# A change to a kernel

A Trainium2 kernel in Tile. Each change is traced through the code before it is run; then its result is given, and at the end why.

## The inputs

From the reference program:

~~~python
D_MODEL = 1024
BATCH = 1
SEQ = 256
DEPTH = 2
N_HEADS = 8
N_KV_HEADS = 2
HEAD_DIM = 64
Q_PER_KV = N_HEADS // N_KV_HEADS
ATTN_WIDTH = N_HEADS * HEAD_DIM
KV_WIDTH = N_KV_HEADS * HEAD_DIM
N_BRANCH = 3
CMP_LEN = 32
CMP_STRIDE = 16
CMP_HIDDEN = 128
SEL_LEN = 64
SEL_TOPK = 16
N_LOCAL_SEL = 2
WINDOW = 512
Q_BLOCK = 64
CONV_WIDTH = D_MODEL // 2
CONV_KERNEL = 31
MIX_WIDTH = ATTN_WIDTH + CONV_WIDTH
IN_WIDTH = ATTN_WIDTH + 6 * KV_WIDTH + N_HEADS * N_BRANCH + 2 * CONV_WIDTH
ROPE_THETA = 500000.0
ROPE_DIM = HEAD_DIM // 4
D_FF = 7 * D_MODEL // 2
N_EXPERTS = 8
TOP_K = 2
MOE_BLOCK = 128
EPS = 1e-6
kernel_name = "hybrid_nsa_conformer_moe"
_drawn_inputs = setup_inputs
def setup_inputs(seed: int = 0) -> dict:
    key = jax.random.key(seed)
    keys = list(jax.random.split(key, 32))
    def nrm(i, shape, scale):
        return scale * jax.random.normal(keys[i], shape, jnp.float32)
    n_dense = (DEPTH + 1) // 2
    n_moe = DEPTH // 2
    x = nrm(0, (BATCH, SEQ, D_MODEL), 1.0)
    offsets = jax.random.randint(keys[1], (BATCH, 1), 0, 2048, dtype=jnp.int32)
    positions = offsets + jnp.arange(SEQ, dtype=jnp.int32)[None, :]
    return {
        "x": x,
        "positions": positions,
        "attn_norm_g": 1.0 + nrm(2, (DEPTH, D_MODEL), 0.02),
        "ffn_norm_g": 1.0 + nrm(3, (DEPTH, D_MODEL), 0.02),
        "w_in": nrm(4, (DEPTH, D_MODEL, IN_WIDTH), D_MODEL ** -0.5),
        "w_out": nrm(5, (DEPTH, MIX_WIDTH, D_MODEL), MIX_WIDTH ** -0.5),
        "q_norm_g": 1.0 + nrm(6, (DEPTH, HEAD_DIM), 0.02),
        "k_norm_g": 1.0 + nrm(7, (DEPTH, N_BRANCH, HEAD_DIM), 0.02),
        "cmp_pos_k": nrm(8, (DEPTH, CMP_LEN, HEAD_DIM), 0.1),
        "cmp_w1_k": nrm(9, (DEPTH, CMP_LEN * HEAD_DIM, CMP_HIDDEN), (CMP_LEN * HEAD_DIM) ** -0.5),
        "cmp_w2_k": nrm(10, (DEPTH, CMP_HIDDEN, HEAD_DIM), CMP_HIDDEN ** -0.5),
        "cmp_pos_v": nrm(11, (DEPTH, CMP_LEN, HEAD_DIM), 0.1),
        "cmp_w1_v": nrm(12, (DEPTH, CMP_LEN * HEAD_DIM, CMP_HIDDEN), (CMP_LEN * HEAD_DIM) ** -0.5),
        "cmp_w2_v": nrm(13, (DEPTH, CMP_HIDDEN, HEAD_DIM), CMP_HIDDEN ** -0.5),
        "conv_w": nrm(14, (DEPTH, CONV_KERNEL, CONV_WIDTH), CONV_KERNEL ** -0.5),
        "conv_b": nrm(15, (DEPTH, CONV_WIDTH), 0.02),
        "conv_ln_g": 1.0 + nrm(16, (DEPTH, CONV_WIDTH), 0.02),
        "conv_ln_b": nrm(17, (DEPTH, CONV_WIDTH), 0.02),
        "ffn_w_gate": nrm(18, (n_dense, D_MODEL, D_FF), D_MODEL ** -0.5),
        "ffn_w_up": nrm(19, (n_dense, D_MODEL, D_FF), D_MODEL ** -0.5),
        "ffn_w_down": nrm(20, (n_dense, D_FF, D_MODEL), D_FF ** -0.5),
        "moe_router": nrm(21, (n_moe, D_MODEL, N_EXPERTS), D_MODEL ** -0.5),
        "moe_w_gate": nrm(22, (n_moe, N_EXPERTS, D_MODEL, D_FF), D_MODEL ** -0.5),
        "moe_w_up": nrm(23, (n_moe, N_EXPERTS, D_MODEL, D_FF), D_MODEL ** -0.5),
        "moe_w_down": nrm(24, (n_moe, N_EXPERTS, D_FF, D_MODEL), D_FF ** -0.5),
    }
def setup_inputs(seed=0):
    import zlib
    import numpy as np
    out = dict(_drawn_inputs(seed))
    spreads = {}
    factors = {'q_norm_g': 5.735, 'k_norm_g': 4.23, 'cmp_pos_k': 7.492, 'conv_ln_b': 3.154}
    for name, (base, spread) in spreads.items():
        noise = np.random.default_rng([zlib.crc32(name.encode()), seed]).standard_normal(out[name].shape)
        drawn = base * np.exp(spread * noise) if base else spread * noise
        out[name] = jnp.asarray(drawn.astype(out[name].dtype))
    for name, factor in factors.items():
        out[name] = (out[name] * factor).astype(out[name].dtype)
    return out
~~~

## The kernel

This version passes the check below. Parts that the changes do not touch are left out, as marked.

~~~python
import math
from contextlib import ExitStack
import numpy as np
import concourse.bass as bass
import concourse.tile as tile
from concourse import mybir
from concourse.bass import ds
from concourse._compat import with_exitstack
F32 = mybir.dt.float32
F32R = mybir.dt.float32r
I32 = mybir.dt.int32
BF16 = mybir.dt.bfloat16
# ... lines 13 to 16 left out
P = 128
D = 1024
S = 256
NB = 2
DK = 8
HEADS = 8
KV = 2
G = 4
HD = 64
NCMP = 15
CMP_LEN = 32
CONV_K = 31
FF = 3584
NE = 8
# ... lines 31 to 33 left out
INV_FREQ = (np.float32(500000.0) ** (np.float32(-2.0) * np.arange(8, dtype=np.float32)
                                     / np.float32(16.0))).astype(np.float32)
TWO_PI_HI = 6.28125
TWO_PI_MID = 1.93500518798828125e-3
TWO_PI_LO = 3.0199159819e-7
MAGIC = 12582912.0
TINY = 1.1754943508222875e-38
# ... lines 41 to 53 stand in the diff
def trunk(ctx: ExitStack, tc: tile.TileContext, x, positions, attn_norm_g, ffn_norm_g, w_in, w_out,
          q_norm_g, k_norm_g, cmp_pos_k, cmp_w1_k, cmp_w2_k, cmp_pos_v, cmp_w1_v, cmp_w2_v,
          conv_w, conv_b, conv_ln_g, conv_ln_b, ffn_w_gate, ffn_w_up, ffn_w_down,
          moe_router, moe_w_gate, moe_w_up, moe_w_down, out):
    nc = tc.nc
    DEPTH = w_in.shape[0]
    const = ctx.enter_context(tc.tile_pool(name="const", bufs=1))
    par = ctx.enter_context(tc.tile_pool(name="par", bufs=1))
    rawp = ctx.enter_context(tc.tile_pool(name="rawp", bufs=RAW))
    wp = ctx.enter_context(tc.tile_pool(name="wp", bufs=WB))
    keep = ctx.enter_context(tc.tile_pool(name="keep", bufs=1))
    act2 = ctx.enter_context(tc.tile_pool(name="act2", bufs=2))
    nsm = ctx.enter_context(tc.tile_pool(name="nsm", bufs=2))
# ... lines 67 to 73 left out
    def bank_b(name="mb"):
        return pb.tile([P, 512], F32, name=name, tag="mb")
    def acc_bank(name="acc"):
        return pacc.tile([P, 2, 512], F32, name=name, tag="acc")
    def w_rows(w, k0, nk, c0, ncol):
        return w[k0 * P:(k0 + nk) * P, c0:c0 + ncol].rearrange("(k p) c -> p k c", p=P)
    def in_items(layer):
        w = w_in[layer]
        its = [(w_rows(w, 0, DK, 512, 256), DK, 256)]
        def conv_in(pair):
# ... lines 84 to 90 stand in the diff
        for w in (wg, wu):
            its += [(w_rows(w, kk * 4, 4, fc * 512, 512), 4, 512) for kk in range(2)]
        return its
    def down_items(wd, fc):
        return [(w_rows(wd, fc * 4 + kk * 2, 2, 0, D), 2, D) for kk in range(2)]
    items = []
    for layer in range(DEPTH):
# ... lines 98 to 104 left out
        for ws in sets:
# ... lines 106 to 111 left out
    class Stream:
        def __init__(self):
            self.raws, self.parts, self.loaded, self.split = {}, [], 0, 0
        def load(self, upto):
            while self.loaded < min(upto, len(items)):
                src, na, nn = items[self.loaded]
# ... lines 118 to 121 left out
        def convert(self, upto):
            while self.split < min(upto, 2 * len(items)):
                ri, half = divmod(self.split, 2)
                if half == 0:
                    self.load(ri + RAW)
                _, na, nn = items[ri]
                per = na // 2
                r = self.raws[ri][:, half * per:(half + 1) * per]
                h = wp.tile([P, per, nn], F32R, name="wh", tag="wh")
                lo = wp.tile([P, per, nn], F32R, name="wl", tag="wl")
# ... lines 132 to 137 left out
        def take(self, ahead=WB):
            if not self.parts:
                self.convert(self.split + 1)
            g, h, lo = self.parts.pop(0)
            self.convert(g + ahead)
            return h, lo
        def more(self, n=1):
            self.convert(self.split + n)
        def take_group(self, n):
            return [self.take(WB - j) for j in range(n)]
    stream = Stream()
    side = []
    def run_side(n=1):
        for _ in range(min(n, len(side))):
# ... lines 152 to 184 left out
    ident = const.tile([P, P], F32, name="ident")
    nc.vector.tensor_scalar(ident, jp, 0.0, None, op0=ALU.is_equal)
# ... lines 187 to 195 left out
        nc.vector.tensor_tensor(lo, src, hi.bitcast(F32), op=ALU.subtract)
    def mm3(dst, ah, al, bh, bl, start, stop, skip=False):
        nc.tensor.matmul(dst, ah, bh, start=start, stop=False, skip_group_check=skip)
        nc.tensor.matmul(dst, ah, bl, start=False, stop=False, skip_group_check=skip)
        nc.tensor.matmul(dst, al, bh, start=False, stop=stop, skip_group_check=skip)
# ... lines 201 to 209 left out
    class Norm:
# ... lines 211 to 215 left out
        def scale(self, b):
# ... lines 217 to 225 left out
        def turn(self, b, banks):
            t = self.xn[b] = nsm.tile([P, D], F32, name="xn")
            for n in range(2):
                ns = slice(n * 512, (n + 1) * 512)
                nc.vector.scalar_tensor_tensor(t[:, ns], xt[:, b, ns], self.rs[:, b:b + 1], self.g[:, ns],
                                               op0=ALU.mult, op1=ALU.mult)
            for n in range(2):
                ks, bs = slice(n * 4, n * 4 + 4), slice(b * P, (b + 1) * P)
                transpose_split(t[:, n * 512:(n + 1) * 512], self.hi[:, ks, bs], self.lo[:, ks, bs],
                                banks[n])
    crow, posr, wgt, w2, kg, qg, cw, cw5, posT, wgH, wgL = ({} for _ in range(11))
    later = {}
# ... lines 238 to 264 left out
    def setup_rope():
# ... lines 266 to 268 left out
        def rope_table(n, cols, posi, name):
# ... lines 270 to 284 left out
            cs = const.tile([n, cols, 2, 8], F32, name=name + "cs")
# ... lines 286 to 293 left out
    def setup_masks():
        cmask = const.tile([P, 2, P], F32, name="cmask")
        nc.vector.memset(cmask[:, 0], 0.0)
        nc.vector.tensor_scalar(cmask[:, 1], upper, BIG, None, op0=ALU.mult)
        swapm = const.tile([P, P], F32, name="swapm")
        nc.vector.tensor_tensor(swapm, jp, jp, op=ALU.mult)
        nc.vector.tensor_scalar(swapm, swapm, 4096.0, None, op0=ALU.is_equal)
        cmpm = const.tile([P, NB, 16], F32, name="cmpm")
        nc.vector.tensor_scalar(cmpm, cend, 0.0, BIG, op0=ALU.is_gt, op1=ALU.mult)
# ... lines 303 to 305 left out
        hm = const.tile([P, HEADS], F32, name="hm")
        hm2 = const.tile([P, HEADS], F32, name="hm2")
        nc.vector.tensor_scalar(hm, hq, 0.0, None, op0=ALU.is_ge)
        nc.vector.tensor_scalar(hm2, hq, 16.0, None, op0=ALU.is_lt)
        nc.vector.tensor_tensor(hm, hm, hm2, op=ALU.mult)
        nc.vector.tensor_scalar(ltm, ltm, 0.0, None, op0=ALU.is_gt)
        later.update(cmask=cmask, swapm=swapm, cmpm=cmpm, cvalid=cvalid, hm=hm)
    def setup_q(layer):
        nc.vector.tensor_scalar(qg[layer], qg[layer], -0.125, None, op0=ALU.mult)
    def setup_layer(layer):
        n = str(layer)
        cw[layer] = par.tile([P, 4, 34], F32, name="cw" + n, tag="cw")
        cw5[layer] = par.tile([P, 4, 34], F32, name="cw5" + n, tag="cw5")
# ... lines 319 to 322 left out
        nc.vector.tensor_scalar(cw5[layer], cw[layer], 0.5, None, op0=ALU.mult)
        wgH[layer] = par.tile([P, DK, 24], F32R, name="wgH" + n, tag="wgH")
        wgL[layer] = par.tile([P, DK, 24], F32R, name="wgL" + n, tag="wgL")
# ... lines 326 to 331 left out
        for half in range(2):
# ... lines 333 to 346 left out
    for layer in range(DEPTH):
        phase = ExitStack()
        act = phase.enter_context(tc.tile_pool(name="attn", bufs=1))
        sm = phase.enter_context(tc.tile_pool(name="attn_sm", bufs=2))
        def t2k(shape, name, dtype=F32):
            return sm.tile(shape, dtype, name=name, tag="t2k", bufs=T2)
        if layer == 0:
            load_params(0, t2k, nc.gpsimd)
        hT, hTL = act_pair("hT")
# ... lines 356 to 361 stand in the diff
        stream.more()
        nrm.turn(0, (bank_a, bank_a))
        if layer:
            nrm.scale(1)
        stream.more()
        pq = [bank_b("pq") for _ in range(NB)]
        ws = []
        for k in range(DK):
            ws.append(stream.take(0))
            if k == 3:
                stream.more()
                nrm.turn(1, (bank_a, bank_a))
                stream.more()
# ... lines 375 to 380 stand in the diff
        cos_c, sin_c = later["cmp"]
        qT = act.tile([P, HEADS, S], F32R, name="qT", tag="qT")
        qss = [sm.tile([P, HEADS], F32, name="qss") for _ in range(NB)]
        qn, qst = {}, {}
        def q_square(b):
            sq = t2k([P, HEADS, HD], "qsq")
            nc.scalar.activation(sq.rearrange("p h d -> p (h d)"), pq[b], AF.Square)
            nc.vector.tensor_reduce(qss[b], sq, AX.X, ALU.add)
            rsqrt_mean(qss[b], qss[b], HD)
        def q_rope(b):
            qn[b] = t2k([P, HEADS, HD], "qn")
            nc.vector.tensor_tensor(qn[b], pq[b].rearrange("p (h d) -> p h d", h=HEADS),
                                    qg[layer][:, None, :].to_broadcast([P, HEADS, HD]), op=ALU.mult)
            rope(sm, qn[b], cos_t[:, b], sin_t[:, b])
        def q_split(b):
            for half in range(2):
                hs = slice(half * G, half * G + G)
                v = qn[b][:, hs]
                nc.vector.tensor_tensor(v, v, qss[b][:, hs, None].to_broadcast([P, G, HD]), op=ALU.mult)
                t = qst[b, half] = t2k([P, G, 2, HD], "qst", F32R)
                nc.scalar.copy(t[:, :, 0], v)
            for half in range(2):
                t = qst[b, half]
                nc.vector.tensor_tensor(t[:, :, 1], qn[b][:, half * G:half * G + G], t[:, :, 0].bitcast(F32),
                                        op=ALU.subtract)
        def q_turn(b, half):
            pt = bank_b("pqT").rearrange("p (g t) -> p g t", g=G)
            src = qst[b, half].bitcast(F32)
# ... lines 409 to 424 stand in the diff
        cvg = nsm.tile([P, D], F32, name="cvg", tag="xn").rearrange("p (c t) -> p c t", c=4)
        def glu(pair, pu):
            for c in range(2):
                th = t2k([P, S], "th")
# ... lines 429 to 449 stand in the diff
            nd = NDT[pair]
# ... lines 451 to 499 stand in the diff
        def k_square(b):
            sq = t2k([P, 2, P], "ksq")
            nc.scalar.activation(sq, pkh[b][:, :, 0].rearrange("p s h d -> p s (h d)"), AF.Square)
            nc.vector.tensor_reduce(kss[b], sq.rearrange("p s (h d) -> p (s h) d", h=KV), AX.X, ALU.add)
            rsqrt_mean(kss[b], kss[b], HD)
        def k_rope(b):
            kn = kns[b] = t2k([P, 4, HD], "kn")
            nc.vector.tensor_tensor(kn.rearrange("p (s h) d -> p s h d", s=2), pkh[b][:, :, 0],
                                    kg[layer][:, 1:3, None, :].to_broadcast([P, 2, KV, HD]), op=ALU.mult)
            nc.scalar.copy(v_sb[:, b], pkh[b][:, :, 1].rearrange("p s h d -> p s (h d)"))
            rope(sm, kn, cos_t[:, b], sin_t[:, b])
        def k_split(b):
            kn = kns[b]
            nc.vector.tensor_tensor(kn, kn, kss[b][:, :, None].to_broadcast([P, 4, HD]), op=ALU.mult)
            kn = kn[:, :, None, :].to_broadcast([P, 4, 2, HD])
            t = kst[b] = [t2k([P, 4, 2, HD], "kst", F32R) for _ in range(2)]
            nc.scalar.copy(t[0], kn)
            nc.vector.tensor_tensor(t[1], kn, t[0].bitcast(F32), op=ALU.subtract)
        def k_turn(b, part):
            pt = bank_a("pkT").rearrange("p (a t) -> p a t", a=4)
            src = kst[b][part].bitcast(F32)
# ... lines 521 to 528 stand in the diff
        st = {}
        steps = [(0, h, 2) for h in range(0, HEADS, 2)] + [(1, h, 1) for h in range(HEADS)]
        def scores(i):
            b, h0, hs = steps[i]
            nk = (b + 1) * P
            pss = bank_a("pss").rearrange("p (h s k) -> p h s k", h=hs, s=2)
            sc2 = t2k([P, 512], "sc2").rearrange("p (h s k) -> p h s k", h=hs, s=2)
            nm = sm.tile([P, hs, 2], F32, name="nm", bufs=4)
            for j in range(hs):
                h = h0 + j
                for part in range(2):
                    nc.tensor.matmul(pss[:, j], qT[:, h, b * P:(b + 1) * P], kT[:, part, :, h // G, :nk],
                                     start=(part == 0), stop=(part == 1))
# ... lines 542 to 561 stand in the diff
                kvg["p"] = acc_bank("pkv").rearrange("p a (i t) -> p a i t", i=2)
            p = kvg["p"]
            wh, wl = stream.take()
            for i in range(2):
                cs_ = slice(i * P, (i + 1) * P)
                mm3(p[:, 0, i], wh[:, cs_], wl[:, cs_], hT[:, k], hTL[:, k], k == 0 and i == 0, k == DK - 1,
                    skip=True)
# ... lines 569 to 574 stand in the diff
            kvc = kvg["kvc"] = t2k([P, 2, S], "kvc")
            nc.scalar.copy(kvc, p[:, 0])
            nc.scalar.activation(gT, p[:24, 1, 0], AF.Tanh, scale=0.5)
        def kv_swap():
            nc.tensor.matmul(kvg["p"][:, 0], later["swapm"], kvg["kvc"], start=True, stop=True)
            pgt = kvg["p"][:, 1]
            for b in range(NB):
                nc.tensor.transpose(pgt[:, b, :24], kvg["gT"][:, b * P:(b + 1) * P], ident[:24, :24])
        def blk_part(i):
            for kv in range(KV):
                for half in range(2):
                    src = kvg["kvc"] if kv == half else kvg["p"][:, 0]
                    r = slice(half * 64, half * 64 + 64)
                    nc.vector.tensor_copy(
                        blk[r, i, :, kv * NCMP:(kv + 1) * NCMP],
                        src[r, i, 16 * half:16 * half + 240].rearrange("p (n l) -> p l n", l=16))
            nc.vector.tensor_copy(blk[:, i, :, 30], posT[layer][:, i])
        def gates_out():
            nc.vector.tensor_scalar(gate, kvg["p"][:, 1, :, :24], 1.0, 0.5, op0=ALU.add, op1=ALU.mult)
            for b in range(NB):
                gc = gate[:, b].rearrange("p (h r) -> p h r", r=3)[:, :, 0]
                nc.vector.tensor_scalar(gc, gc, later["cvalid"][:, b:b + 1], None, op0=ALU.mult)
        kcT = act.tile([P, KV, 2, 16], F32R, name="kcT")
        vblk = act.tile([P, HEADS, HD], F32, name="vblk")
        cmp_t = {}
        def cmp_hidden(q):
            if q == 0:
                cmp_t["ph"] = bank_b("ph").rearrange("p (i n) -> p i n", i=2)
            i = q // 2
            for li in range(q % 2 * 8, q % 2 * 8 + 8):
                nc.tensor.matmul(cmp_t["ph"][:, i, :31], w1[i][:, li], blk[:, i, li, :31],
                                 start=(li == 0), stop=(li == 15))
        def cmp_gelu():
            ph = cmp_t["ph"]
# ... lines 609 to 624 left out
        def cmp_heads():
# ... lines 626 to 632 left out
            kc = sm.tile([16, KV, HD], F32, name="kc", bufs=1)
            nc.gpsimd.memset(kc, 0.0)
            nc.vector.tensor_scalar(kc[:NCMP], pkc[:NCMP, :P].rearrange("p (h d) -> p h d", h=KV), 0.5, None,
                                    op0=ALU.mult)
            sq = sm.tile([NCMP, KV, HD], F32, name="kcsq", tag="kcd", bufs=1)
            nc.vector.tensor_tensor(sq, kc[:NCMP], kc[:NCMP], op=ALU.mult)
            ss = sm.tile([NCMP, KV], F32, name="kcss")
            nc.vector.tensor_reduce(ss, sq, AX.X, ALU.add)
            rsqrt_mean(ss, ss, HD)
# ... lines 642 to 648 stand in the diff
            nc.vector.tensor_tensor(kc, kc, ss[:, :, None].to_broadcast([NCMP, KV, HD]), op=ALU.mult)
            nc.vector.tensor_tensor(kc, kc, kg[layer][:NCMP, 0][:, None, :].to_broadcast([NCMP, KV, HD]),
                                    op=ALU.mult)
            rope(sm, kc, cos_c[:, 0], sin_c[:, 0])
            kcd = cmp_t["kcd"] = sm.tile([16, KV, 2, HD], F32, name="kcd", bufs=1)
            nc.vector.tensor_copy(kcd, cmp_t["kc"][:, :, None, :].to_broadcast([16, KV, 2, HD]))
        def cmp_keys():
            pt = bank_b("pkc")[:, :32].rearrange("p (k n) -> p k n", k=KV)
            for kv in range(KV):
                nc.tensor.transpose(pt[:, kv], cmp_t["kcd"][:, kv].rearrange("p c d -> p (c d)"),
# ... lines 659 to 665 stand in the diff
            for c in range(4):
                nc.tensor.transpose(ptp[:, c], pr[:, c * P:(c + 1) * P], ident)
            prT = t2k([P, 4, P], "prT")
            nc.scalar.copy(prT, ptp)
            st[i] = prT
        def values(i):
            b, h0, hs = steps[i]
            if h0 == 0:
                pos[b] = acc_bank("po")
            prT = st.pop(i).rearrange("p (h s c) t -> p h s c t", h=hs, s=2)
            for j in range(hs):
                h = h0 + j
                kv = h // G
                for s in range(2):
                    for c in range(b + 1):
                        nc.tensor.matmul(pos[b][:, s, h * HD:(h + 1) * HD], prT[:, j, s, c],
                                         v_sb[:, c, s, kv * HD:(kv + 1) * HD], start=(c == 0), stop=(c == b))
        cst = {}
        def cmp_scores(b):
            psc = bank_b("psc")[:, :2 * P].rearrange("p (h a n) -> p h a n", h=HEADS, a=2)
# ... lines 686 to 692 stand in the diff
            nc.vector.tensor_tensor(sc, sc, mn[:, :, None].to_broadcast([P, HEADS, 16]), op=ALU.subtract)
            pcm = sm.tile([P, HEADS, 16], F32, name="pcmp")
            nc.scalar.activation(pcm, sc, AF.Exp, scale=-1.0)
            cst[b] = pcm
        def cmp_probs(b):
            pcm = cst[b]
            ptc = bank_b("ptc")
            nc.tensor.transpose(ptc[:, :P], pcm.rearrange("p h n -> p (h n)"), ident)
            pcT = sm.tile([P, P], F32, name="pcT")
            nc.scalar.copy(pcT, ptc[:, :P])
            nc.vector.tensor_reduce(rsum[b][:, :, 0], pcm, AX.X, ALU.add)
            cfc = sm.tile([P, HEADS], F32, name="cfc")
            nc.vector.tensor_scalar(cfc, rsum[b][:, :, 0], TINY, None, op0=ALU.max)
            nc.vector.reciprocal(cfc, cfc)
            nc.vector.tensor_tensor(cfc, cfc, gates[b][:, :, 0], op=ALU.mult)
            cst[b] = pcT, cfc
        def cmp_values(b):
            pcT, cfc = cst.pop(b)
            poc = bank_b("poc")
            nc.tensor.matmul(poc, pcT, vblk.rearrange("p h d -> p (h d)"), start=True, stop=True)
            o2 = t2k([P, HEADS, HD], "o2")
            nc.vector.tensor_tensor(o2, poc.rearrange("p (h d) -> p h d", h=HEADS),
                                    cfc[:, :, None].to_broadcast([P, HEADS, HD]), op=ALU.mult)
            nc.vector.tensor_tensor(ob[b], ob[b], o2, op=ALU.add)
        def join(b):
            cf = sm.tile([P, HEADS, 2], F32, name="cf")
            nc.vector.tensor_scalar(cf, rsum[b][:, :, 1:], TINY, None, op0=ALU.max)
            nc.vector.reciprocal(cf, cf)
            nc.vector.tensor_tensor(cf, cf, gates[b][:, :, 1:], op=ALU.mult)
            for s in range(2):
                o = t2k([P, HEADS, HD], "o2") if s else ob[b]
                nc.vector.tensor_tensor(o, pos[b][:, s].rearrange("p (h d) -> p h d", h=HEADS),
                                        cf[:, :, s:s + 1].to_broadcast([P, HEADS, HD]), op=ALU.mult)
                if s:
                    nc.vector.tensor_tensor(ob[b], ob[b], o, op=ALU.add)
        def turn(b):
# ... lines 729 to 739 stand in the diff
            nc.scalar.activation(mean, pm[:, :S], AF.Copy, scale=1.0 / 512)
            sqv = act.tile([P, 4, S], F32, name="sqv", tag="a4")
            for c in range(0, 4, 2):
                nc.vector.tensor_tensor(cv[:, c:c + 2], cv[:, c:c + 2], mean[:, None, :].to_broadcast([P, 2, S]),
                                        op=ALU.subtract)
                nc.scalar.activation(sqv[:, c:c + 2], cv[:, c:c + 2], AF.Square)
            ln["sq"] = sqv
        def ln_var():
            pv = bank_b("pvar")
            for b in range(NB):
                for c in range(4):
                    nc.tensor.matmul(pv[:, b:b + 1], ln["sq"][:, c, b * P:(b + 1) * P], ones[:, 0:1],
                                     start=(c == 0), stop=(c == 3))
            rv = sm.tile([P, NB], F32, name="rv")
            rsqrt_mean(rv, pv[:, :NB], 512)
            ln["rv"] = rv
        def ln_scale():
            pr = bank_b("prs")
            for b in range(NB):
                nc.tensor.matmul(pr[:, b * P:(b + 1) * P], ln["rv"][:, b:b + 1].to_broadcast([P, P]), ident,
# ... lines 760 to 814 stand in the diff
                nc.vector.tensor_tensor(xt[:, b], xt[:, b], pout[b].rearrange("p n d -> p (n d)"), op=ALU.add)
            manual.close()
            break
        phase = ctx.enter_context(ExitStack())
        act = phase.enter_context(tc.tile_pool(name="mixer", bufs=1))
        mx2 = phase.enter_context(tc.tile_pool(name="mixer2", bufs=2))
        sm = phase.enter_context(tc.tile_pool(name="mixer_sm", bufs=2))
        hT, hTL = act_pair("hF")
        i = layer // 2
        hid = {}
        if layer % 2 == 0:
# ... lines 826 to 836 left out
            def params_in():
                setup_q(layer + 1)
                setup_layer(layer + 1)
                later["rtH"] = par.tile([P, DK, NE], F32R, name="rtH")
                later["rtL"] = par.tile([P, DK, NE], F32R, name="rtL")
                evac_split(later["rtH"], later["rtL"], rt)
            def ffn_in(fc, beside=None):
                banks = []
                for bank in (bank_a, bank_b):
                    pbk = [bank("pgu").rearrange("p (i t) -> p i t", i=2) for _ in range(2)]
                    for k in range(DK):
                        if beside and bank is bank_a and k in (3, 5):
                            beside(k // 2 - 1)
                        wh, wl = stream.take()
# ... lines 851 to 863 left out
            def ffn_first():
                pg = [bank_a("pgt") for _ in range(NB)]
                ws = []
# ... lines 867 to 878 left out
                pu = [bank_b("put") for _ in range(NB)]
                for k in range(DK):
                    w = stream.take()
                    for b in range(NB):
                        token_mm(pu[b], w, b, k)
                        if k < 1:
                            sgs.append(sm.tile([P, 512], F32, name="sgt", tag="sg"))
# ... lines 886 to 893 left out
            def ffn_out(fc):
# ... lines 895 to 906 left out
                else:
                    ws = stream.take_group(4)
# ... lines 909 to 947 left out
        for b in range(NB):
            other = lg[:, b][:, None, :].to_broadcast([P, NE, NE])
            own = lg[:, b][:, :, None].to_broadcast([P, NE, NE])
            gt = sm.tile([P, NE, NE], F32, name="gt")
# ... lines 952 to 963 left out
        slot = act.tile([P, NB, NE], F32, name="slot")
        nc.vector.scalar_tensor_tensor(slot.rearrange("p b e -> p (b e)"), ppos[:, :2 * NE], 1.0,
                                       sel.rearrange("p b e -> p (b e)"), op0=ALU.add, op1=ALU.mult)
        nc.vector.tensor_scalar(slot, slot, 1.0, None, op0=ALU.subtract)
# ... lines 968 to 1002 left out
            gs = sm.tile([P, NB], F32, name="gs")
# ... lines 1004 to 1025 left out
            ovr = sm.tile([P, NE, NE], F32, name="gt")
# ... lines 1027 to 1179 left out
def kernel(**inputs):
# ... lines 1181 to 1187 left out
    for name in _INS:
        a = _np.ascontiguousarray(inputs[name])
        arrays[f"in_{name}_dram"] = a
        args.append(nc.dram_tensor(f"in_{name}_dram", a.shape, _mybir.dt.from_np(a.dtype), kind="ExternalInput").ap())
    for i, (shape, dtype) in enumerate(_OUTS):
        dt = _mybir.dt.from_np(_np.dtype(dtype))
        args.append(nc.dram_tensor(f"out_{i}_dram", shape, dt, kind="ExternalOutput").ap())
# ... lines 1195 to 1198 left out
~~~

## The check

Each version is built for the chip and then run in the instruction-level simulator with its race detector on. The run must end, and the outputs must be finite and agree with the reference within bounds. A version can fail by a data race, a semaphore race, a deadlock, NaN or inf, wrong values, a read of memory that it has not written, or a refusal by the build. The simulator fills memory that was never written with NaN and refuses most reads of bytes that still belong to an earlier tile. Tile gives a tile its slot at its first write; tiles of one tag take their slots in the order in which the code first writes them, while other ready work may be reordered; a deadlock over slots is found when the kernel is built. The race detector takes semaphore waits and drains, with what follows from them, as order. Queue order serves between TensorE's matmuls and transposes, except in the row-tile case below; on another engine it does not order a compute instruction's write after an earlier compute instruction's read, whatever the distance. It also counts as data races, when nothing orders them, two engines on one PSUM bank and 32-partition quadrant, reads included; two matmuls from different row tiles of one tiling mode into one bank and quadrant; and two Pool instructions in which different Q7 cores both read or both write the same 16 partitions, the cores being counted from each operand's start partition. A wait on an engine's compute instruction covers its earlier compute instructions. Most reads of SBUF or PSUM bytes last written under another tensor's name are refused, padding included.

## Change 1, to the kernel above

~~~diff
--- before.py
+++ after.py
@@ -41,13 +41,21 @@
 STOP = None
 RAW = 7
 WB = 4
-NDT = (13, 20)
+NDT = (20, 20)
+ORDER = ("kv", "uA", "uB", "kvg")
+GAP = 12
+POS = dict(qs0=0, qs1=1, qr0=1, qx0=3, qt00=5, qt01=6, qr1=4, qx1=6, qt10=8, qt11=9, ks0=8, ks1=8, kr0=9, kx0=11,
+           kr1=12, kx1=14, kt00=15, kt01=16, kt10=18, kt11=19, kvo=47, swap=48, gate=48, blk0=48, blk1=48, ph0=49,
+           ph1=50, ph2=51, ph3=52, gelu=53, heads=54, cnorm=55, keys=56, lmerge=50, lmean=51, lvar=53, lscale=55, lout=57,
+           cs0=57, cs1=57, cp0=58, cp1=59, cv0=60, cv1=61, join0=34, join1=52, turn0=62, turn1=66)
+POS.update({f"S{i}": 19 + 2 * i for i in range(12)})
+POS.update({f"P{i}": 22 + 2 * i + i // 2 for i in range(12)})
+POS.update({f"V{i}": 24 + 2 * i + i // 2 for i in range(12)})
+TV = [0] * 24 + [2] * 24 + [2] * 12 + [0] * 16
+TG = [0] * 24 + [1] * 24 + [1] * 12 + [0] * 16
+FLUSH = 52
+SETUP = (13, 14)
 T2 = 8
-TV = [1] * 8 + [0, 0, 0, 0, 1, 0, 0, 1, 0, 0] + [1] * 6 + [4] * 8
-TG = [1, 2] * 4 + [1] * 16 + [3] * 8
-QPOS = [0, 1, 2, 5, 11, 12, 7, 13, 17, 18]
-KPOS = [0, 1, 2, 3, 8, 9, 11, 12, 14, 15]
-BPOS = [4, 5, 6, 7, 8, 8, 9, 10, 11, 9, 10, 11]
 def sub_ap(t, offset, ap):
     return bass.AP(tensor=t.tensor, offset=t.offset + offset, ap=ap)
 @with_exitstack
@@ -84,7 +92,10 @@
             return [(w_rows(w, 0, DK, 1304 + part * 512 + pair * 256, 256), DK, 256) for part in range(2)]
         def rows(c0):
             return [(w_rows(w, kk * 4, 4, c0, 512), 4, 512) for kk in range(2)]
-        its = rows(0) + conv_in(0) + rows(768) + conv_in(1) + its
+        parts = {"kv": rows(768), "uA": conv_in(0), "uB": conv_in(1), "kvg": its}
+        its = rows(0)
+        for name in ORDER:
+            its += parts[name]
         return its + [(w_rows(w_out[layer], kk * 2, 2, 0, D), 2, D) for kk in (2, 3, 0, 1)]
     def mix_items(wg, wu, wd, fc):
         its = []
@@ -356,6 +367,8 @@
         nrm = Norm(gb if layer else gb0, hT, hTL, pending)
         def token_mm(dst, w, b, k):
             mm3(dst, hT[:, k, b * P:(b + 1) * P], hTL[:, k, b * P:(b + 1) * P], w[0], w[1], k == 0, k == DK - 1)
+        def setup_first():
+            setup_layer(0)
         nrm.scale(0)
         if layer == 0:
             nrm.scale(1)
@@ -375,6 +388,7 @@
             token_mm(pq[0], ws[k], 0, k)
         if layer == 0:
             setup_rope()
+            setup_q(0)
         for k in range(DK):
             token_mm(pq[1], ws[k], 1, k)
         cos_t, sin_t = later["tok"]
@@ -409,16 +423,19 @@
             for g in range(G):
                 nc.tensor.transpose(pt[:, g], src[:, g].rearrange("p a d -> p (a d)"), ident)
             nc.scalar.copy(qT[:, half * G:half * G + G, b * P:(b + 1) * P], pt)
-        def conv_proj(between):
-            pu = acc_bank("pu").rearrange("p c (i t) -> p c i t", i=2)
-            for part in range(2):
-                for k in range(DK):
-                    wh, wl = stream.take()
-                    for c in range(2):
-                        mm3(pu[:, c, part], wh[:, c * P:(c + 1) * P], wl[:, c * P:(c + 1) * P],
-                            hT[:, k], hTL[:, k], part == 0 and k == 0, part == 1 and k == DK - 1, skip=True)
-                    between(part * DK + k)
-            return pu
+        pus = {}
+        def conv_proj(pair, n):
+            part, k = divmod(n, DK)
+            if n == 0:
+                pus[pair] = acc_bank("pu").rearrange("p c (i t) -> p c i t", i=2)
+            pu = pus[pair]
+            wh, wl = stream.take()
+            for c in range(2):
+                mm3(pu[:, c, part], wh[:, c * P:(c + 1) * P], wl[:, c * P:(c + 1) * P],
+                    hT[:, k], hTL[:, k], part == 0 and k == 0, part == 1 and k == DK - 1, skip=True)
+            if n == 2 * DK - 1:
+                glu(pair, pu)
+        ready = set()
         hpad = act.tile([P, 4, S + CONV_K - 1], F32, name="hpad")
         nc.gpsimd.memset(hpad[:, :, :CONV_K - 1], 0.0)
         cv = nsm.tile([P, D], F32, name="cv", tag="xn").rearrange("p (c t) -> p c t", c=4)
@@ -429,21 +446,22 @@
                 nc.scalar.activation(th, pu[:, c, 1], AF.Tanh, scale=0.5)
                 nc.vector.scalar_tensor_tensor(hpad[:, 2 * pair + c, CONV_K - 1:], th, 1.0, pu[:, c, 0],
                                                op0=ALU.add, op1=ALU.mult)
+            ready.add(pair)
         def tap_v(c, j):
             src = hpad[:, c, j:j + S]
             if j == 0:
-                nc.vector.tensor_scalar(cv[:, c], src, cw5l[:, c, 0:1], cwl[:, c, 31:32],
+                nc.vector.tensor_scalar(cv[:, c], src, cw5[layer][:, c, 0:1], cw[layer][:, c, 31:32],
                                         op0=ALU.mult, op1=ALU.add)
             else:
-                nc.vector.scalar_tensor_tensor(cv[:, c], src, cw5l[:, c, j:j + 1], cv[:, c],
+                nc.vector.scalar_tensor_tensor(cv[:, c], src, cw5[layer][:, c, j:j + 1], cv[:, c],
                                                op0=ALU.mult, op1=ALU.add)
         def tap_g(c, j, first):
             src = hpad[:, c, j:j + S]
             if first:
-                nc.scalar.activation(cvg[:, c], src, AF.Copy, scale=cw5l[:, c, j:j + 1])
+                nc.scalar.activation(cvg[:, c], src, AF.Copy, scale=cw5[layer][:, c, j:j + 1])
             else:
                 tap = sm.tile([P, S], F32, name="tap", bufs=3)
-                nc.scalar.activation(tap, src, AF.Copy, scale=cw5l[:, c, j:j + 1])
+                nc.scalar.activation(tap, src, AF.Copy, scale=cw5[layer][:, c, j:j + 1])
                 nc.gpsimd.tensor_tensor(cvg[:, c], cvg[:, c], tap, op=ALU.add)
         vs, gs = [], []
         for pair in range(2):
@@ -451,49 +469,22 @@
             vs.append([lambda c=c, j=j: tap_v(c, j) for j in range(nd) for c in (2 * pair, 2 * pair + 1)])
             gs.append([lambda c=c, j=j, nd=nd: tap_g(c, j, j == nd) for j in range(nd, CONV_K)
                        for c in (2 * pair, 2 * pair + 1)])
-        slots = [0]
-        ready = [0]
-        def taps(more=0):
-            k = slots[0]
-            slots[0] += 1
-            for units, n in ((vs, TV[k] + more), (gs, TG[k] + more)):
-                for _ in range(n):
-                    for u in units[:ready[0]]:
-                        if u:
-                            u.pop(0)()
-                            break
-        q_list = [lambda: q_square(0), lambda: q_square(1), lambda: q_rope(0), lambda: q_split(0),
-                  lambda: q_turn(0, 0), lambda: q_turn(0, 1), lambda: q_rope(1), lambda: q_split(1),
-                  lambda: q_turn(1, 0), lambda: q_turn(1, 1)]
-        def at(lst, positions, n):
-            for f, p in zip(lst, positions):
-                if p == n:
-                    f()
-        def beside_a(n):
-            if layer == 0 and n == 0:
-                setup_q(0)
-            at(q_list, QPOS, n)
-            if layer == 0 and n == 10:
-                setup_layer(0)
-        pu = conv_proj(beside_a)
-        cwl, cw5l = cw[layer], cw5[layer]
-        glu(0, pu)
-        ready[0] = 1
+        def some(lst, n):
+            for _ in range(n):
+                for pair in sorted(ready):
+                    if lst[pair]:
+                        lst[pair].pop(0)()
+                        break
         w1 = load_w1(layer)
         load_w2(layer)
         gf = bcast_row("gf", ffn_norm_g, layer * D, D, nc.sync, tag="g")
-        if layer == 0:
-            setup_masks()
-        cmask, cmpm, hm = later["cmask"], later["cmpm"], later["hm"]
         pk = [bank_a("pkk") for _ in range(NB)]
-        for k in range(DK):
+        pkh = [t.rearrange("p (s t h d) -> p s t h d", s=2, t=2, h=KV) for t in pk]
+        def kv_proj(k):
             w = stream.take()
             for b in range(NB):
                 token_mm(pk[b], w, b, k)
-            at(q_list, QPOS, 16 + k)
-            taps()
         kss = [sm.tile([P, 4], F32, name="kss") for _ in range(NB)]
-        pkh = [t.rearrange("p (s t h d) -> p s t h d", s=2, t=2, h=KV) for t in pk]
         kT = act.tile([P, 2, 2, KV, S], F32R, name="kT")
         v_sb = act.tile([P, NB, 2, P], F32, name="v_sb")
         kns, kst = {}, {}
@@ -521,8 +512,6 @@
             for a in range(4):
                 nc.tensor.transpose(pt[:, a], src[:, a].rearrange("p c d -> p (c d)"), ident)
             nc.scalar.copy(kT[:, part, :, :, b * P:(b + 1) * P].rearrange("p s h t -> p (s h) t"), pt)
-        k_square(0)
-        k_square(1)
         rsum = [sm.tile([P, HEADS, 3], F32, name="rsum") for _ in range(NB)]
         ob = [t2k([P, HEADS, HD], "o") for _ in range(NB)]
         pos = {}
@@ -542,20 +531,11 @@
             for j in range(hs):
                 for s in range(2):
                     nc.vector.tensor_tensor_reduce(
-                        sc2[:, j, s], pss[:, j, s], cmask.rearrange("p a k -> p (a k)")[:, S - nk:],
+                        sc2[:, j, s], pss[:, j, s], later["cmask"].rearrange("p a k -> p (a k)")[:, S - nk:],
                         1.0, HUGE, ALU.add, ALU.min, nm[:, j, s:s + 1])
                     nc.scalar.activation(sc2[:, j, s], sc2[:, j, s], AF.Exp, bias=nm[:, j, s:s + 1],
                                          scale=-1.0, accum_out=rsum[b][:, h0 + j, 1 + s:2 + s])
             st[i] = sc2.rearrange("p h s k -> p (h s k)")
-        k_list = [lambda: k_rope(0), lambda: k_split(0), lambda: k_rope(1), lambda: k_split(1),
-                  lambda: k_turn(0, 0), lambda: k_turn(0, 1), lambda: k_turn(1, 0), lambda: k_turn(1, 1),
-                  lambda: scores(0), lambda: scores(1)]
-        def beside_b(n):
-            at(k_list, KPOS, n)
-            taps()
-        pu = conv_proj(beside_b)
-        glu(1, pu)
-        ready[0] = 2
         kvg = {}
         def kv_gate_proj(k):
             if k == 0:
@@ -569,6 +549,7 @@
             mm3(p[:24, 1, 0], wgH[layer][:, k], wgL[layer][:, k], hT[:, k], hTL[:, k], k == 0, k == DK - 1)
         blk = act.tile([P, 2, 16, 32], F32, name="blk", tag="a4")
         gate = act.tile([P, NB, 24], F32, name="gate")
+        gates = [gate[:, b].rearrange("p (h r) -> p h r", r=3) for b in range(NB)]
         def kv_gate_out():
             p = kvg["p"]
             gT = kvg["gT"] = sm.tile([24, S], F32, name="gT", tag="row", bufs=1)
@@ -642,7 +623,7 @@
             vr = sm.tile([P, HD], F32, name="vr", tag="hx", bufs=1)
             nc.vector.tensor_scalar(vr, pv[:, :HD], 0.5, None, op0=ALU.mult)
             nc.vector.tensor_tensor(vblk, vr[:, None, :].to_broadcast([P, HEADS, HD]),
-                                    hm[:, :, None].to_broadcast([P, HEADS, HD]), op=ALU.mult)
+                                    later["hm"][:, :, None].to_broadcast([P, HEADS, HD]), op=ALU.mult)
             cmp_t.update(kc=kc, ss=ss)
         def cmp_norm():
             kc, ss = cmp_t["kc"][:NCMP], cmp_t["ss"]
@@ -659,7 +640,6 @@
                                     ident[:16, :16])
             evac_split(kcT[:, :, 0], kcT[:, :, 1], pt)
         mix, mixL = act_pair("mix")
-        gates = [gate[:, b].rearrange("p (h r) -> p h r", r=3) for b in range(NB)]
         def probs(i):
             pr = st[i]
             ptp = bank_b("ptp").rearrange("p (c t) -> p c t", c=4)
@@ -686,7 +666,7 @@
             for h in range(HEADS):
                 nc.tensor.matmul(psc[:, h], qT[:, h, b * P:(b + 1) * P], kcT[:, h // G], start=True, stop=True)
             sc = sm.tile([P, HEADS, 16], F32, name="scmp")
-            nc.vector.tensor_tensor(sc, psc[:, :, 0], cmpm[:, b][:, None, :].to_broadcast([P, HEADS, 16]), op=ALU.add)
+            nc.vector.tensor_tensor(sc, psc[:, :, 0], later["cmpm"][:, b][:, None, :].to_broadcast([P, HEADS, 16]), op=ALU.add)
             nc.vector.tensor_tensor(sc, psc[:, :, 1], sc, op=ALU.add)
             mn = sm.tile([P, HEADS], F32, name="mncmp")
             nc.vector.tensor_reduce(mn, sc, AX.X, ALU.min)
@@ -729,11 +709,12 @@
             bs = slice(b * P, (b + 1) * P)
             transpose_split(ob[b].rearrange("p h d -> p (h d)"), mix[:, 0:4, bs], mixL[:, 0:4, bs], bank_b)
         ln = {}
-        def ln_mean():
-            pm = bank_b("pmean")
+        def ln_merge():
             for c in range(0, 4, 2):
                 if NDT[c // 2] < CONV_K:
                     nc.vector.tensor_tensor(cv[:, c:c + 2], cv[:, c:c + 2], cvg[:, c:c + 2], op=ALU.add)
+        def ln_mean():
+            pm = bank_b("pmean")
             for c in range(4):
                 nc.tensor.matmul(pm[:, :S], ones, cv[:, c], start=(c == 0), stop=(c == 3))
             mean = sm.tile([P, S], F32, name="mean", tag="row", bufs=1)
@@ -760,55 +741,72 @@
                                  start=True, stop=True)
             sqv = ln["sq"]
             for c in range(4):
-                nc.vector.scalar_tensor_tensor(cv[:, c], cv[:, c], cw5l[:, c, 32:33], pr[:, :S],
+                nc.vector.scalar_tensor_tensor(cv[:, c], cv[:, c], cw5[layer][:, c, 32:33], pr[:, :S],
                                                op0=ALU.mult, op1=ALU.mult)
-                nc.scalar.activation(sqv[:, c], cv[:, c], AF.Tanh, bias=cw5l[:, c, 33:34])
+                nc.scalar.activation(sqv[:, c], cv[:, c], AF.Tanh, bias=cw5[layer][:, c, 33:34])
+        def ln_out():
+            sqv = ln["sq"]
             for c in range(4):
-                nc.vector.tensor_scalar(cv[:, c], cv[:, c], cw5l[:, c, 33:34], None, op0=ALU.add)
+                nc.vector.tensor_scalar(cv[:, c], cv[:, c], cw5[layer][:, c, 33:34], None, op0=ALU.add)
                 nc.vector.scalar_tensor_tensor(cv[:, c], sqv[:, c], 1.0, cv[:, c], op0=ALU.add, op1=ALU.mult)
                 evac_split(mix[:, 4 + c], mixL[:, 4 + c], cv[:, c])
-        n = len(steps)
-        def after_proj():
-            kv_swap()
-            gates_out()
-            blk_part(0)
-            blk_part(1)
-        b_list = [after_proj] + [lambda q=q: cmp_hidden(q) for q in range(4)] + [
-            cmp_gelu, cmp_heads, cmp_norm, cmp_keys, ln_mean, ln_var, ln_scale]
-        for i in range(n + 1):
-            if i:
-                values(i - 1)
-            if i < n:
-                probs(i)
-            if i + 2 < n:
-                scores(i + 2)
-            if i < 4:
-                kv_gate_proj(2 * i)
-                kv_gate_proj(2 * i + 1)
-                if i == 3:
-                    kv_gate_out()
-            at(b_list, BPOS, i)
-            if i in (5, 12):
-                join(i // 10)
-            if i < 8:
-                taps(0 if i < 7 else 4 * CONV_K)
         pout = [acc_bank("pout") for _ in range(NB)]
         def out_mm(w, kf, b):
             for n in range(2):
                 ns = slice(n * 512, (n + 1) * 512)
                 mm3(pout[b][:, n], mix[:, kf, b * P:(b + 1) * P], mixL[:, kf, b * P:(b + 1) * P],
                     w[0][:, ns], w[1][:, ns], kf == 4, kf == 3)
-        ends = [[lambda: cmp_scores(0), lambda: cmp_scores(1)], [lambda: cmp_probs(0), lambda: cmp_probs(1)],
-                [lambda: cmp_values(0), lambda: cmp_values(1)], [lambda: turn(0), lambda: turn(1)]]
-        for k in range(4):
-            w = stream.take()
-            for b in range(NB):
-                out_mm(w, 4 + k, b)
-                ends[k][b]()
-        ws = stream.take_group(4)
+        dense = []
+        for name in ORDER:
+            dense += {"kv": [lambda k=k: kv_proj(k) for k in range(DK)],
+                      "uA": [lambda k=k: conv_proj(0, k) for k in range(2 * DK)],
+                      "uB": [lambda k=k: conv_proj(1, k) for k in range(2 * DK)],
+                      "kvg": [lambda k=k: kv_gate_proj(k) for k in range(DK)]}[name]
+        dense += [lambda: None] * GAP
+        ws = []
+        def out_conv(k, b):
+            if b == 0:
+                ws.append(stream.take())
+            out_mm(ws[k], 4 + k, b)
+        def out_attn(k, b):
+            if b == 0 and k == 0:
+                ws.extend(stream.take_group(4))
+            out_mm(ws[4 + k], k, b)
+        dense += [lambda k=k, b=b: out_conv(k, b) for k in range(4) for b in range(NB)]
+        dense += [lambda k=k, b=b: out_attn(k, b) for b in range(NB) for k in range(4)]
+        events = []
         for b in range(NB):
-            for k in range(4):
-                out_mm(ws[k], k, b)
+            events += [(f"qs{b}", lambda b=b: q_square(b))]
+        for b in range(NB):
+            events += [(f"qr{b}", lambda b=b: q_rope(b)), (f"qx{b}", lambda b=b: q_split(b)),
+                       (f"qt{b}0", lambda b=b: q_turn(b, 0)), (f"qt{b}1", lambda b=b: q_turn(b, 1))]
+        events += [(f"ks{b}", lambda b=b: k_square(b)) for b in range(NB)]
+        for b in range(NB):
+            events += [(f"kr{b}", lambda b=b: k_rope(b)), (f"kx{b}", lambda b=b: k_split(b)),
+                       (f"kt{b}0", lambda b=b: k_turn(b, 0)), (f"kt{b}1", lambda b=b: k_turn(b, 1))]
+        for i in range(len(steps)):
+            events += [(f"S{i}", lambda i=i: scores(i)), (f"P{i}", lambda i=i: probs(i)),
+                       (f"V{i}", lambda i=i: values(i))]
+            if i == 3:
+                events += [("kvo", kv_gate_out), ("swap", kv_swap), ("gate", gates_out), ("join0", lambda: join(0))]
+        events += [("join1", lambda: join(1))]
+        events += [(f"blk{i}", lambda i=i: blk_part(i)) for i in range(2)]
+        events += [(f"ph{q}", lambda q=q: cmp_hidden(q)) for q in range(4)]
+        events += [("gelu", cmp_gelu), ("heads", cmp_heads), ("cnorm", cmp_norm), ("keys", cmp_keys)]
+        events += [("lmerge", ln_merge), ("lmean", ln_mean), ("lvar", ln_var), ("lscale", ln_scale), ("lout", ln_out)]
+        for b in range(NB):
+            events += [(f"cs{b}", lambda b=b: cmp_scores(b)), (f"cp{b}", lambda b=b: cmp_probs(b)),
+                       (f"cv{b}", lambda b=b: cmp_values(b)), (f"turn{b}", lambda b=b: turn(b))]
+        for slot in range(len(dense)):
+            dense[slot]()
+            if layer == 0 and slot in SETUP:
+                (setup_first, setup_masks)[SETUP.index(slot)]()
+            for name, f in events:
+                if POS[name] == slot:
+                    f()
+            more = 4 * CONV_K if slot == FLUSH else 0
+            some(vs, TV[slot] + more)
+            some(gs, TG[slot] + more)
         phase.close()
         if STOP == ("attn", layer):
             for b in range(NB):
~~~

### Trace

1. The diff, hunk by hunk.
   - Constants: `NDT` becomes (20, 20). `ORDER`, `GAP`, `POS`, `FLUSH`, `SETUP`, `TV` and `TG` replace the position lists.
   - `in_items`: the weight stream is reordered by `ORDER`.
   - `setup_first` wraps `setup_layer(0)`, and `setup_q(0)` moves up behind `setup_rope()`.
   - `conv_proj` becomes one step per call, with its acc tile kept in `pus`. Taps read `cw5[layer]` directly, and `some` replaces `taps`.
   - `kv_proj` is one step. `k_square`, the k list and the calls to `scores` become events. Masks are read through `later`.
   - `gates` views are made earlier. `ln_mean` is split into `ln_merge` and `ln_mean`, and `ln_scale` into `ln_scale` and `ln_out`.
   - The step loop is replaced by `dense` slots, an `events` list and taps after each slot.

2. Slot map. `kv` gives 8 slots (0 to 7), `uA` 16 (8 to 23), `uB` 16 (24 to 39), `kvg` 8 (40 to 47), `GAP` 12 (48 to 59), `out_conv` 8 (60 to 67) and `out_attn` 8 (68 to 75), which makes 76. `TV` has 24+24+12+16 = 76 entries, and so has `TG`. No index runs past the end.

3. Does the weight stream still match its consumers? `its` is `rows(0)`, then the parts in `ORDER`, then w_out rows for kk 2, 3, 0, 1. `dense` walks the same `ORDER`. `out_conv(k)` uses kf 4 to 7, and `out_attn` takes the group of four for kf 0 to 3. The orders agree.

4. Is layer 0's setup done before use? `setup_q(0)` precedes slot 0, and `q_rope(0)` runs at slot 1. `setup_layer(0)` at slot 13 precedes the taps (from slot 24) and `wgH` (slot 40). `setup_masks` at 14 precedes S0 at 19, swap at 48 and heads at 54. `kg[0]` is read at slot 9 by `k_rope(0)`, ahead of `setup_layer`. The lines that fill `kg` are left out, so this stays undecided.

5. Acc slots. The pool's count is left out, but two live tiles can be tested. `pu` of pair 0 lives over slots 8 to 23, where `glu(0,...)` ends it. `pu` of pair 1 starts at 24, and V0 at 24 starts `pos[0]`. At slot 34 `join0` stands in `events` before V4, so `pos[0]` is finished before `pos[1]` starts. `pkv` starts at 40, after `glu(1)` at 39, and ends with the gate and blk events at 48. `pos[1]` ends with join1 at 52, and `pout` starts at 60. Never more than two are live.

6. The t2k tag, 8 slots. At slot 4 the live tiles are `qst` twice and `qn[1]`. At slot 12 they are `kst` twice and `kn[1]`. At slot 41 `scores(11)` writes while `sc2` of steps 8 to 10 waits for P8 at 42, with `ob[0]` and perhaps a `prT` live too. The sum stays below 8. How many parameter tiles sit there before slot 13 is left out, though the peak of three beside them equals the old one (`qn[0]` with two `qst`).

7. Steps of scores, probs and values. i=0: S at 19, P at 22, V at 24. i=5: S at 29, P at 34, V at 36. i=11: S at 41, P at 49, V at 51. Each S precedes its P and each P its V. The last `kT` part is written at 19 by kt11, which is listed before S0, so S0 reads written bytes.

8. Who writes what `join` reads? It runs
   `nc.vector.tensor_tensor(cf, cf, gates[b][:, :, 1:], op=ALU.mult)`.
   `gates` holds views of `gate`, an `act` tile in a pool of bufs=1 opened afresh for each layer. `gate` has these printed writers only, both in `gates_out`:
   `nc.vector.tensor_scalar(gate, kvg["p"][:, 1, :, :24], 1.0, 0.5, ...)` and the following in-place multiplication of `gc`.
   `gates_out` is event "gate", at slot 48. It cannot come sooner, since `kvg["p"]` is created by `kv_gate_proj(0)` at slot 40 and its transposes by `kv_swap` at 48.

9. When does `join(0)` run? `POS["join0"]` is 34. The loop runs `if POS[name] == slot: f()`, so at slot 34, with `uB` at its step 10, `join(0)` multiplies `cf` by `gate[:, 0]`. No gate projection has been issued by then: `kvg` slots begin at 40. The events list does place "gate" before "join0", but list order only counts inside one slot. Could dependency tracking put the read behind the write? Tracking follows program order: a read traced first is ordered before the later write, not after it. The deleted loop had `after_proj` at position 4 and `join(0)` at i = 5, so it had this order. The reading instruction therefore meets a tile with no write at all, in layer 0, on every schedule. `join(1)` at 52 follows the gate at 48 and is sound; `cmp_probs` at 58 and 59 is too.

10. The conv taps against the layer norm. From slot 24, `some(vs, 2)` drains pair 0: 20 taps × 2 chunks = 40 units, done by slot 43. Pair 1 became ready at 39, so slots 44 to 49 give it 12 of 40 units. `gs` has 22 units a pair: slots 24 to 45 drain pair 0, and 46 to 49 give pair 1 four. `lmerge` is at 50 and `lmean` at 51, while the remaining units are flushed at the end of 52. Is this harmless because addition commutes? For the vector taps the merge alone would be harmless, but `ln_mean` subtracts the mean and squares `cv` at 51, before many taps of pair 1 have landed. Tap_g units after 50 go into `cvg`, which nothing merges again. Finite wrong values would follow here, independently of step 9.

11. Remaining places. `ln_out` at 57 precedes `out_conv` at 60. `turn0` at 62 and `turn1` at 66 precede `out_attn` at 68. `cmp_scores` at 57 follows `cmp_keys` at 56. `blk` at 48 stands after swap in the list, and `kvo` at 47 precedes both. These orders hold.

12. Weighing. Two faults are certain on every schedule: the read of `gate` at slot 34 before its write at 48, and the layer norm over unfinished conv sums. The first is met earlier in program order, and as a read of memory that nothing has written it stops the run before any output is compared. The forecast is a refused read of unwritten memory, with wrong values as the fault lying behind it. The most likely other label is NaN from the same read.

Verdict before the run: it reads memory that it has not written, or goes out of bounds (chance of passing: 2 in 100).

### Result

The version read memory that it had not written, or went out of bounds.

~~~text
RuntimeError: Attempt to read data for sbuf tensor gate_348 (id: 82) accessed memory that's uninitialized
~~~

## Trying a fix

Step 9 found it: `gate_348` is the tile `gate`, read by `join(0)` at slot 34, written at 48. Delaying `join0` would hold `pos[0]` against `pkv`, so `kvg` moves before `uB`. Step 10's unfinished sums put `lmerge` and `lmean` after the flush at 52.

~~~diff
--- before.py
+++ after.py
@@ -43,9 +43,9 @@
 WB = 4
 NDT = (20, 20)
-ORDER = ("kv", "uA", "uB", "kvg")
+ORDER = ("kv", "uA", "kvg", "uB")
 GAP = 12
 POS = dict(qs0=0, qs1=1, qr0=1, qx0=3, qt00=5, qt01=6, qr1=4, qx1=6, qt10=8, qt11=9, ks0=8, ks1=8, kr0=9, kx0=11,
-           kr1=12, kx1=14, kt00=15, kt01=16, kt10=18, kt11=19, kvo=47, swap=48, gate=48, blk0=48, blk1=48, ph0=49,
-           ph1=50, ph2=51, ph3=52, gelu=53, heads=54, cnorm=55, keys=56, lmerge=50, lmean=51, lvar=53, lscale=55, lout=57,
+           kr1=12, kx1=14, kt00=15, kt01=16, kt10=18, kt11=19, kvo=31, swap=31, gate=31, blk0=31, blk1=31, ph0=49,
+           ph1=50, ph2=51, ph3=52, gelu=53, heads=54, cnorm=55, keys=56, lmerge=53, lmean=53, lvar=54, lscale=55, lout=57,
            cs0=57, cs1=57, cp0=58, cp1=59, cv0=60, cv1=61, join0=34, join1=52, turn0=62, turn1=66)
 POS.update({f"S{i}": 19 + 2 * i for i in range(12)})
~~~

`kvg` fills slots 24 to 31 and `gate` is written at 31, before `join0` at 34. `pkv` ends before `pu` of pair 1 starts at 32, and `join0` ends `pos[0]` before V4, so two acc tiles live at most. Pair 1 is ready at 47, its taps are flushed at 52, and `lmerge` follows at 53, after `ph3` has read `blk`. The left-out bank counts and the t2k load around slot 31 remain the risk. Chance of passing: 85 in 100.

The patched version passed the check.

The run confirms that `gate` is written before `join(0)` and that acc slots and t2k suffice at build; it was not run on a chip. The patch cures the fault and keeps the slot scheme, but gives up the order `uB` before `kvg` and the later slots of the gate and blk events. Moving `lmerge`, `lmean` and `lvar` was not tested alone. The forecast's doubts rested on left-out counts.

## Why change 1 failed

The check's printed rule decides: a version can fail by a read of memory that it has not written, and `join(0)`'s read of `gate` is one. Tile's tracking follows the order in which the code issues instructions, so it cannot put an earlier read behind a later write. Before the change the one step loop issued the gate's writer one pass ahead of its first reader. A chip would be harmed: `join(0)` would scale by leftover bytes, since no gate has been computed by then (not run).

The trace in hindsight. Steps 8 and 9 decided it, and they hold.

Recounted: 76 slots; V3 at 31 and V4 at 34; pair 0's 40 vector units end at slot 43 and its 22 others at 45; in the failing version pair 1 has 12 and 4 by slot 49.

Step 10's second fault is real in the code, but no run showed it, since the failing version stopped earlier. The patched version lacks it: pair 1 is ready at 47, gets 12 vector units over slots 47 to 52, and the flush at the end of 52 issues the other 28 before `lmerge` at 53.

Steps 4, 5 and 6 rested in part on left-out lines (`kg`, the acc count, parameter tiles). The patched version keeps `kr0=9` and `SETUP = (13, 14)` and passes, which settles the `kg` doubt. It builds, so the slots of both tags suffice for its order.

To carry over. When a nested loop is replaced by a table of slot positions, compare for each tile the slot in which its bytes are first written with the slot of their first read, and for a sum the slot of its last addition with the slot that reads it as finished; the order of the event list helps only within one slot.
